# A change to a kernel

A Trainium2 kernel in Tile. Each change is traced through the code before it is run; then its result is given, and at the end why.

## The inputs

From the reference program:

~~~python
D_MODEL = 1024
BATCH = 1
SEQ = 1024
DEPTH = 1
DEC_BATCH = 8
DEC_SEQ = 8
PAST_LEN = 8192
PAGE_SIZE = 128
HEAD_DIM = 64
D_MIX = D_MODEL
D_A = D_MIX // 2
A_GROUPS = D_A // HEAD_DIM
CHUNK = 128
N_HEADS = (D_MIX - D_A) // HEAD_DIM
D_B = N_HEADS * HEAD_DIM
N_KV = 2
GQA = N_HEADS // N_KV
KV_COLS = N_KV * HEAD_DIM
CMP_BLOCK = 32
CMP_STRIDE = 16
CMP_RATIO = CMP_BLOCK // CMP_STRIDE
CMP_HIDDEN = 128
SLC_BLOCK = 64
TOP_N = 16
WINDOW = 512
ROPE_THETA = 10000.0
EPS = 1e-6
Q_BLOCK = 64
WIN_QBLOCK = 128
SCALE = HEAD_DIM ** -0.5
NEG = -1e30
FORCE = 1e9
D_IN = 3 * D_A + D_B + 6 * KV_COLS + 3 * N_HEADS + D_B
kernel_name = 'hymba_gmlp_nsa_decode_step'
_drawn_inputs = setup_inputs
def setup_inputs(seed: int = 0) -> dict:
    key = jax.random.key(seed)
    ks = jax.random.split(key, 17)
    n_pages = PAST_LEN // PAGE_SIZE
    n_used = DEC_BATCH * n_pages
    n_phys = n_used + max(1, n_used // 4)
    win_buf = min(WINDOW, PAST_LEN)
    def nrm(k, shape, scale):
        return jax.random.normal(k, shape, jnp.float32) * scale
    perm = jax.random.permutation(ks[4], n_phys)
    return {
        'x_prompt': nrm(ks[0], (BATCH, SEQ, D_MODEL), 1.0),
        'x_sample': nrm(ks[1], (DEC_BATCH, DEC_SEQ, D_MODEL), 1.0),
        'cache_kv': nrm(ks[2], (DEPTH, n_phys, PAGE_SIZE, 4, N_KV, HEAD_DIM), 1.0),
        'state_win': nrm(ks[3], (DEPTH, DEC_BATCH, win_buf, 2, N_KV, HEAD_DIM), 1.0),
        'page_table': perm[:n_used].reshape(DEC_BATCH, n_pages).astype(jnp.int32),
        'norm_g': 1.0 + nrm(ks[5], (DEPTH, D_MODEL), 0.02),
        'w_in': nrm(ks[6], (DEPTH, D_MODEL, D_IN), D_MODEL ** -0.5),
        'ln_g': 1.0 + nrm(ks[7], (DEPTH, D_A), 0.02),
        'ln_b': nrm(ks[8], (DEPTH, D_A), 0.02),
        'w_s': nrm(ks[9], (DEPTH, A_GROUPS, CHUNK, CHUNK), CHUNK ** -0.5),
        'b_s': 1.0 + nrm(ks[10], (DEPTH, A_GROUPS, CHUNK), 0.1),
        'cmp_pos': nrm(ks[11], (DEPTH, 2, CMP_BLOCK, HEAD_DIM), 0.1),
        'w_cmp1': nrm(ks[12], (DEPTH, 2, CMP_BLOCK * HEAD_DIM, CMP_HIDDEN), (CMP_BLOCK * HEAD_DIM) ** -0.5),
        'b_cmp1': nrm(ks[13], (DEPTH, 2, CMP_HIDDEN), 0.02),
        'w_cmp2': nrm(ks[14], (DEPTH, 2, CMP_HIDDEN, HEAD_DIM), CMP_HIDDEN ** -0.5),
        'w_out': nrm(ks[15], (DEPTH, D_MIX, D_MODEL), D_MIX ** -0.5),
        'final_g': 1.0 + nrm(ks[16], (D_MODEL,), 0.02),
    }
def setup_inputs(seed=0):
    import zlib
    import numpy as np
    out = dict(_drawn_inputs(seed))
    spreads = {}
    factors = {'cache_kv': 4.104,
     'ln_g': 2.831,
     'ln_b': 2.957,
     'cmp_pos': 5.563,
     'b_cmp1': 8.0,
     'final_g': 2.854}
    for name, (base, spread) in spreads.items():
        noise = np.random.default_rng([zlib.crc32(name.encode()), seed]).standard_normal(out[name].shape)
        drawn = base * np.exp(spread * noise) if base else spread * noise
        out[name] = __import__('jax').numpy.asarray(drawn.astype(out[name].dtype))
    for name, factor in factors.items():
        out[name] = (out[name] * factor).astype(out[name].dtype)
    return out
~~~

## The kernel

This version passes the check below. Parts that the changes do not touch are left out, as marked.

~~~python
from contextlib import ExitStack
import numpy as np
import concourse.bass as bass
import concourse.tile as tile
from concourse import mybir
from concourse.masks import make_identity
from concourse._compat import with_exitstack
F32 = mybir.dt.float32
F32R = mybir.dt.float32r
BF16 = mybir.dt.bfloat16
I32 = mybir.dt.int32
AF = mybir.ActivationFunctionType
ALU = mybir.AluOpType
AX = mybir.AxisListType
PSUM = bass.MemoryType.PSUM
DRAM = bass.MemoryType.DRAM
P = 128
SEQ = 1024
NS = 64
NB = 8
TD = 8
T = NS + SEQ
NT = 9
DM = 1024
KC = DM // P
DA = 512
HD = 64
PAST = 8192
EPS = 1e-6
NEG = -1e30
SCALE = 0.125
# ... lines 32 to 37 stand in the diff
    LAG = 0.1
    def __init__(self):
        self.t = {"PE": 0.0, "ACT": 0.0, "DVE": 0.0, "POOL": 0.0, "DMA": 0.0}
        self.busy = 0.0
        self.written, self.used, self.home, self.turn = {}, {}, {}, {}
# ... lines 43 to 45 left out
    def place(self, ap, pool, tag, bufs):
        k = self.turn.get((pool, tag), 0)
        self.turn[pool, tag] = k + 1
        home = self.home[self.name(ap)] = (pool, tag, k % bufs)
        self.used.setdefault(home, {})
    def free(self, pool, tag, bufs, ahead=0):
        return max(self.used.get((pool, tag, (self.turn.get((pool, tag), 0) + ahead) % bufs), {}).values(), default=0.0)
    def ready(self, ap):
        return self.written.get(self.name(ap), 0.0)
    def issue(self, eng, took, outs, ins, after=0.0):
# ... lines 56 to 66 left out
class Timed:
    def __init__(self, engine, name, clock):
        self.engine, self.label, self.clock, self.table = engine, name, clock, None
    def __getattr__(self, op):
        fn = getattr(self.engine, op)
# ... lines 72 to 85 left out
    def cost(self, op, out, ins, args, kw, outs):
# ... lines 87 to 100 left out
        if self.label == "ACT":
# ... lines 102 to 104 left out
            fn = args[2] if len(args) > 2 else None
# ... lines 106 to 111 left out
        self.pool, self.label, self.bufs, self.clock, self.count = pool, name, bufs, clock, {}
    def tile(self, shape, dtype, name, tag=None, bufs=None):
        kw = {k: v for k, v in (("tag", tag), ("bufs", bufs)) if v is not None}
        ap = self.pool.tile(shape, dtype, name=name, **kw)
        self.count[tag or name] = bufs or self.bufs
        self.clock.place(ap, self.label, tag or name, bufs or self.bufs)
        return ap
    def free(self, tag, ahead=0):
# ... lines 120 to 128 left out
):
    nc = tc.nc
    clock = Clock()
    V, A, G, TE, SY = (Timed(e, n, clock) for e, n in ((nc.vector, "DVE"), (nc.scalar, "ACT"), (nc.gpsimd, "POOL"),
                                                       (nc.tensor, "PE"), (nc.sync, "SP")))
    def pool(es, name, bufs=1, space=None, side=None):
        kw = {} if space is None else {"space": space}
        if side is not None:
            kw["side"] = side
        if space is not DRAM:
            kw["reuse_waits"] = "tile"
        return Pool(es.enter_context(tc.tile_pool(name=name, bufs=bufs, **kw)), name, bufs, clock)
# ... lines 141 to 144 left out
    dram = pool(ctx, "dram", 1, DRAM)
# ... lines 146 to 151 left out
    cp = pool(ctx, "cp")
    ident = cp.tile([P, P], F32, name="ident")
    make_identity(nc, ident)
    pers = pool(ctx, "pers")
    vn = pers.tile([P, NT, 256], F32, name="vn")
    gates = pers.tile([P, NT, 24], F32, name="gates")
    V.memset(gates[:, 0, :], 0.0)
# ... lines 159 to 165 stand in the diff
        pxT = pool(es, "pxT")
        puz = pool(es, "puz")
        pws = [pool(es, "pw0"), pool(es, "pw1")][::-1]
        praw = pool(es, "praw", 2)
        pk1 = pool(es, "pk1")
        ptmp = pool(es, "ptmp", 2)
        psA = pool(es, "psA", 4, PSUM)
        psT = pool(es, "psT", 4, PSUM)
        xh0 = pxT.tile([P, KC, NS + T], F32R, name="xh")
        xh = xh0[:, :, NS:]
        xl = pxT.tile([P, KC, T], F32R, name="xl")
        def rstd_of(ms):
            a, b, c = (ptmp.tile([P, NT], F32, name=f"rs{i}", tag=f"rs{i}", bufs=4)[:, :ms.shape[1]] for i in range(3))
            V.tensor_scalar(a, ms, EPS, None, op0=ALU.add)
# ... lines 180 to 182 left out
        def newton(a, b, c):
            V.tensor_tensor(b, c, c, op=ALU.mult)
            V.tensor_tensor(b, b, a, op=ALU.mult)
            V.tensor_scalar(b, b, -0.5, 1.5, op0=ALU.mult, op1=ALU.add)
            V.tensor_tensor(c, c, b, op=ALU.mult)
            return c
        def load_w(c0, n, perm=None):
# ... lines 190 to 193 left out
        def load_raw(c0, n, perm=None, low=(V, V)):
# ... lines 195 to 199 left out
            for half in range(2):
                raw = praw.tile([P, 4, 280], F32, name="wraw", tag="wraw")
# ... lines 202 to 214 left out
        def proj_tok(w, n, evac, tiles=(1, 2, 3, 4, 5, 6, 7, 8, 0)):
            wh, wl = w
            for t in tiles:
                c0, m = tok_cols(t)
# ... lines 219 to 234 left out
        with ExitStack() as es2:
            px = pool(es2, "px", 2)
# ... lines 237 to 244 left out
            X = {}
# ... lines 246 to 253 left out
            def square(t):
                n, (xt, cuts) = tok_cols(t)[1], X[t]
                sq = px.tile([P, DM], BF16, name="sq", tag="sq", bufs=1)
                for i, cs in enumerate(cuts):
                    A.activation(sq[:n, cs], xt[:n, cs], AF.Square, scale=1.0 / 32,
                                 accum_out=ss2 if i else ss[:n, t:t + 1])
            def root_a(t):
                rs = [ptmp.tile([P, NT], F32, name=f"rs{i}", tag=f"rs{i}", bufs=4)[:, :1] for i in range(3)]
# ... lines 262 to 265 left out
            def root_b(t):
                rs = X[t][2]
# ... lines 268 to 302 left out
            turn = (1, 2, 3, 4, 5, 6, 7, 8, 0)
            with tc.manual_schedule(engines={mybir.EngineType.PE, mybir.EngineType.Activation, mybir.EngineType.DVE}):
# ... lines 305 to 319 left out
                for i, t in enumerate(turn):
# ... lines 321 to 333 left out
                    if i == 1:
                        w_v0 = load_raw(C_V, 256, low=(G, G))
# ... lines 336 to 340 left out
            with tc.high_priority(-3000):
                onb = px.tile([P, 9], F32, name="onb", bufs=1)
                SY.dma_start(onb[:, 8:9], c_gather[:, 8:9])
                for q in range(4):
                    for m in range(4):
                        r0 = 32 * q + 8 * m
                        SY.dma_start(onb[r0:r0 + 8, 0:8],
                                     c_gather[32 * q:32 * q + 32, 0:8].rearrange("(n m) k -> m n k", m=4)[m])
                ptb = px.tile([P, P, 4], I32, name="ptb", tag="sq", bufs=1)
                SY.dma_start(ptb.rearrange("p a b -> p (a b)"),
# ... lines 351 to 364 stand in the diff
        late = pool(es, "late")
        aT = pk1.tile([P, 4, T], F32, name="aT")
        cosB = late.tile([P, NT, 64], F32, name="cosB")
        sinB = late.tile([P, NT, 64], F32, name="sinB")
# ... lines 369 to 374 left out
        SY.dma_start(lngB, ln_g[0:1, :].to_broadcast([P, 512]))
        SY.dma_start(lnbB, ln_b[0:1, :].to_broadcast([P, 512]))
# ... lines 377 to 381 left out
        for g in range(8):
            SY.dma_start(bsB[(g % 2) * 64:(g % 2) * 64 + 64, g // 2, :], b_s[0, g:g + 1, :].to_broadcast([64, P]))
        es3 = es.enter_context(ExitStack())
# ... lines 385 to 401 left out
        def ln_mix(t):
            c0, n = tok_cols(t)
# ... lines 404 to 496 left out
                st = ptmp.tile([P, 6], F32, name="st", tag="st")
# ... lines 498 to 507 left out
        for p_ in range(4):
# ... lines 509 to 529 left out
        def ev_q(i):
            def f(cb, t0, n, acc):
# ... lines 532 to 542 left out
                for j, x in ((0, q), (1, r)):
                    SY.dma_start(q_scr[j, :, g, t0:t0 + n], x)
                    if t0 == 0:
                        V.tensor_copy(qsT[:, j, g, :], x[:, 0:NS])
# ... lines 547 to 556 left out
        def ev_zb(i):
            def f(cb, t0, n, acc):
                s = puz.tile([P, 364], F32, name="uz", tag="uz", bufs=3)
                A.activation(s[:, :n], acc[:, :n], AF.Silu)
                SY.dma_start(b_scr[:, 2 * i + cb, t0:t0 + n], s[:, :n])
            return f
        w_zb1 = load_w(0, 256, perm=[(C_ZB + h * 256 + g * 64, 64) for g in (2, 3) for h in (0, 1)])
        proj_col(w_zb0, 2, ev_zb(0))
        proj_col(w_zb1, 2, ev_zb(1))
# ... lines 566 to 576 stand in the diff
    zlast = pers2.tile([P, 4, P], F32, name="zlast")
    def keys_T(kv_t, kt):
        pk = psP.tile([P, 4, P], F32, name="pk3", tag="p")
        for i in range(4):
            TE.transpose(pk[:, i, :], kv_t[:, i, 0:P], ident)
        A.copy(kt, pk.rearrange("p a t -> p (a t)"))
        return kt
    def probs_T(Pt, n, pT, copy=None):
        m = Pt.shape[1] // n
        pp_ = psP.tile([P, 4, P], F32, name="pp3", tag="p")
        for i in range(m):
            TE.transpose(pp_[:n, i, :], Pt[:, i * n:i * n + n], ident)
        (copy or V.tensor_copy)(pT[:n, :m], pp_[:n, :m])
        return [pT[:n, i, :] for i in range(m)]
    def weighted(o, pTs, vals, first, last):
        for i, pT in enumerate(pTs):
            for r in range(4):
                TE.matmul(o[r * 32:r * 32 + 32, :], pT[:, r * 32:r * 32 + 32],
                          vals[r // 2][i][:, (r % 2) * 64:(r % 2) * 64 + 64],
                          start=(first and i == 0), stop=(last and i == len(pTs) - 1), tile_position=(0, r * 32))
    with ExitStack() as es:
# ... lines 598 to 617 left out
        expm = c2.tile([P, P], F32, name="expm")
        rows = cache_kv.rearrange("l n t (c k) h d -> (l n t c) (k h d)", c=2)
# ... lines 620 to 673 left out
        for h in range(2):
            hs = slice(h * 64, h * 64 + 64)
# ... lines 676 to 710 left out
        def window(p_):
            st = st_w[:, p_]
            kvw = pt2.tile([P, 2, 4, 256], F32, name="kvw", tag="G", bufs=1)
            kvt, kts = [kvw[:, b2] for b2 in range(2)], []
# ... lines 715 to 720 left out
            for b2 in range(2):
                yield [kvw], [tp]
                kts.append(keys_T(kvt[b2], pat.tile([P, 512], F32, name="ktw", tag="WT", bufs=2)))
# ... lines 724 to 729 left out
            ps = psP.tile([P, 512], F32, name="psw", tag="p")
# ... lines 731 to 747 left out
            for k in range(2):
                A.activation(Sn[:, k * NS:k * NS + NS], Sn[:, k * NS:k * NS + NS], AF.Exp, bias=st[:, 2, k:k + 1],
                             accum_out=st[:, 1, k:k + 1])
# ... lines 751 to 761 left out
        def pair_tail(p_, G2, kcT, vc):
# ... lines 763 to 782 left out
            ps = psP.tile([P, 512], F32, name="ps", tag="p")
# ... lines 784 to 806 left out
            for cc in range(4):
                for r in range(4):
                    TE.matmul(po[r * 32:r * 32 + 32, :64], pcT[:, cc, r * 32:r * 32 + 32],
                              vc[r // 2][:, cc, (r % 2) * 64:(r % 2) * 64 + 64],
                              start=(cc == 0), stop=(cc == 3), tile_position=(0, r * 32))
            yield [po], []
            V.tensor_scalar(ocmp[:, p_, :], po[:, :64], gs[:, p_, 0:1], None, op0=ALU.mult)
        def selection():
            yield [imp], []
            scores = pt2.tile([P, 512], F32, name="scores", tag="pc", bufs=1)
            sc, sd, selb, m8 = (scores[:, i * 136:i * 136 + (136 if i < 3 else 16)] for i in range(4))
# ... lines 818 to 820 left out
            V.reduce_sum(sc[:, 1:127], imp[:, 5:509].rearrange("p (j a) -> p j a", a=4), axis=AX.X)
            V.tensor_tensor(sc[:, 1:127], sc[:, 1:127], imp[:, 4:508].rearrange("p (j a) -> p j a", a=4)[:, :, 0],
                            op=ALU.add)
            V.max(m8[:, 0:8], sc)
            V.match_replace(sd, m8[:, 0:8], sc, -3e38)
            V.max(m8[:, 8:16], sd)
            V.match_replace(sc, m8[:, 8:16], sd, -3e38)
            V.tensor_scalar(selb, sc, -1e37, NEG, op0=ALU.is_ge, op1=ALU.mult)
            for p_ in range(4):
# ... lines 830 to 842 stand in the diff
            Rt, U = {}, {}
            def load(n):
                R = Rt[n] = pr.tile([P, 4, 512], F32, name="R", tag="R")
                G.indirect_dma_start(R.rearrange("p j e -> p (j e)"), None, fours,
                                     bass.IndirectOffsetOnAxis(idx[:, n:n + 1], axis=0))
# ... lines 848 to 858 left out
            def product(qi, acc, kv_, j):
                Uv = U[qi, kv_].rearrange("p j (h b) n -> p j b h n", h=2)
                for db in range(2):
                    for r_ in range(2):
                        TE.matmul(acc[:, kv_], w1[:, 2 * kv_ + r_, 2 * j + db, :], Uv[:, j, db, :, r_:r_ + 128],
# ... lines 864 to 898 left out
                        G2 = pt2.tile([P, 2, 2, 512], F32, name="G", tag="G", bufs=1)
# ... lines 900 to 909 left out
        def prompt_attention():
# ... lines 911 to 923 left out
            def prep_split(Q):
                Q["qh"] = pq.tile([P, 8, P], F32R, name="qh", tag="qh", bufs=1)
                Q["ql"] = pqa.tile([P, 8, P], F32R, name="ql", tag="ql", bufs=1)
                for hf in range(2):
                    hs = slice(hf * 4, hf * 4 + 4)
                    A.copy(Q["qh"][:, hs], Q["qr"][:, hs])
                    V.tensor_tensor(Q["ql"][:, hs], Q["qr"][:, hs], Q["qh"][:, hs].bitcast(F32), op=ALU.subtract)
            class Cmp:
# ... lines 932 to 935 left out
                def scores(self, h):
# ... lines 937 to 940 left out
                    ps = psS.tile([P, 512], F32, name="psc", tag="s")
# ... lines 942 to 961 left out
                def turn(self, half):
                    if half == 0:
                        return
                    pp_ = psP.tile([P, 4, P], F32, name="ppc", tag="p")
# ... lines 966 to 978 left out
            class Att:
# ... lines 980 to 985 left out
                    self.st = pat.tile([P, 3, 2, 2], F32, name="st", tag="st", bufs=6)
# ... lines 987 to 989 left out
                def scores(self, h):
                    Q, br, st, chunks = self.Q, self.br, self.st, self.chunks
                    gh, Px, neg, masks = self.g * 2 + h, [], st[:, 0, h, 0:1], caus.rearrange("p a k -> p (a k)")
                    for ci, (x0, n) in enumerate(chunks):
                        ps = psS.tile([P, 512], F32, name="ps", tag="s")
# ... lines 995 to 1001 left out
                        if far or diag:
                            V.tensor_tensor_reduce(out=pe_[:, :n], in0=ps[:, :n],
                                                   in1=masks[:, :n] if far else masks[:, 640 - n:], op0=ALU.add, op1=ALU.max,
                                                   scale=1.0, scalar=-3e38, accum_out=m)
# ... lines 1006 to 1040 left out
                def turn(self, half):
                    for ci, h in self.units(half):
                        n = self.chunks[ci][1]
                        pp_ = psP.tile([P, 4, P], F32, name="ppp", tag="p")
                        for a in range(n // P):
                            TE.transpose(pp_[:, a, :], self.Ps[h][ci][:, a * P:(a + 1) * P], ident)
                        pT = pat.tile([P, 4, P], F32, name="pT", tag="PT", bufs=4)
# ... lines 1048 to 1069 left out
            steps = [(n, g, br) for n in range(8) for g, br in [(None, None)] + [(g, br) for g in range(4) for br in range(2)]]
# ... lines 1071 to 1126 left out
        with tc.manual_schedule(engines={mybir.EngineType.PE, mybir.EngineType.Activation, mybir.EngineType.DVE}):
# ... lines 1128 to 1132 left out
            while streams or later:
# ... lines 1134 to 1138 left out
                    need.pop("end", None)
                t = clock.t["PE"]
                at_ = {k: when(n) for k, n in need.items()}
                behind = sorted(streams, key=lambda k: did[k] / total[k])
                order_ = [k for k in ["end"] + behind if k in need and at_[k] <= t - (0.0 if k == "cmp" else 0.3)]
# ... lines 1144 to 1158 stand in the diff
        woh = pwo2.tile([P, KC, DM], F32R, name="woh")
        raws, wol = [], []
        zbs = c3.tile([P, 4, NS], F32, name="zbs")
        mts = c3.tile([P, KC, NS], F32, name="mts")
        zero = c3.tile([P, 24], F32, name="zero")
        G.memset(zero, 0.0)
        both = c3.tile([P, P], F32, name="both")
        for hf in range(2):
            V.tensor_tensor(both[:, hf * 64:hf * 64 + 64], ident[:, 0:64], ident[:, 64:P], op=ALU.add)
        todo = {}
        def at(step, fn):
            todo.setdefault(step, []).append(fn)
        def big(name):
# ... lines 1172 to 1178 stand in the diff
            else:
                for h in range(2):
                    r0 = DA + h * 256 + (k - 4) * 64
                    SY.dma_start(raw[h * 64:h * 64 + 64], w_out[0, r0:r0 + 64, :])
# ... lines 1183 to 1189 stand in the diff
            (V if k % 2 else V).tensor_tensor(wol[k], raw, woh[:, k].bitcast(F32), op=ALU.subtract)
        def rsqrt(y, x, t):
            V.tensor_scalar(t.bitcast(I32), x.bitcast(I32), 1, None, op0=ALU.logical_shift_right)
            V.tensor_scalar(y.bitcast(I32), t.bitcast(I32), -1.0, float(0x5f3759df), op0=ALU.mult, op1=ALU.add)
            for three in (3.0, 12.0, 768.0):
                V.tensor_scalar(t, x, y, y, op0=ALU.mult, op1=ALU.mult)
                V.tensor_scalar(y, t, three, y, op0=ALU.subtract, op1=ALU.mult)
        class OutTile:
            def __init__(self, t):
# ... lines 1199 to 1205 stand in the diff
                self.mh = p3b.tile([P, 64 + KC * P], F32R, name="mh", tag="mh")[:, :KC * P].rearrange(
                    "p (k t) -> p k t", t=P)
                A.copy(self.mh, self.mt)
            def low(self):
                self.ml = p3b.tile([P, 64 + KC * P], F32R, name="ml", tag="ml")[:, :KC * P].rearrange(
                    "p (k t) -> p k t", t=P)
                V.tensor_tensor(self.ml, self.mt, self.mh.bitcast(F32), op=ALU.subtract)
# ... lines 1213 to 1215 left out
            def product(self, i):
                hf, i = divmod(i, 3 * KC)
                if i == 0:
                    self.acc = psC.tile([P, 512], F32, name="yacc", tag="a", bufs=2)
                k, c = divmod(i, 3)
                mm, ww = ((self.mh, woh[:, k]), (self.mh, wol[k]), (self.ml, woh[:, k]))[c]
                TE.matmul(self.acc, mm[:, k], ww[:, hf * 512:hf * 512 + 512], start=(i == 0),
                          stop=(i == 3 * KC - 1))
            def add(self, hf, acc):
                x = self.xt[:, hf * 512:hf * 512 + 512]
                V.tensor_tensor(x, x, acc, op=ALU.add)
            def square(self):
                junk = p3b.tile([P, DM], BF16, name="junk", tag="junk", bufs=1)
                self.ss = p3b.tile([P, 4], F32, name="ss3", tag="ss3")
                A.activation(junk, self.xt, AF.Square, accum_out=self.ss[:, 0:1])
            def root(self, total=None):
                ss = self.ss
                V.tensor_scalar(ss[:, 1:2], ss[:, 0:1] if total is None else total, 1.0 / DM, EPS, op0=ALU.mult,
                                op1=ALU.add)
# ... lines 1235 to 1240 left out
        class SampleTile(OutTile):
            def __init__(self):
                self.mt = mts
            def zero(self):
                self.wh = p3b.tile([P, 64 + KC * P], F32R, name="mhs", tag="mh")
                self.wl = p3b.tile([P, 64 + KC * P], F32R, name="mls", tag="ml")
                self.mh, self.ml = (w[:, 64:].rearrange("p (k t) -> p k t", t=P)[:, :, 0:64] for w in (self.wh, self.wl))
                for w in (self.wh, self.wl):
                    G.tensor_copy(w[:, 0:64], zero[:, 0:1].to_broadcast([P, 64]))
                    G.tensor_copy(w[:, 64:].rearrange("p (k t) -> p k t", t=P)[:, :, 64:P],
                                  zero[:, None, 0:1].to_broadcast([P, KC, 64]))
            def residual(self):
                xf = pkv[1].tile([P, 2, 512], F32, name="xf", tag="kv")
                self.xt, self.fg = xf[:, 0], xf[:, 1]
                for hf in range(2):
                    hs, cs = slice(hf * 64, hf * 64 + 64), slice(hf * 512, hf * 512 + 512)
                    SY.dma_start(self.xt[hs], x_sample.rearrange("b t d -> (b t) d")[:, cs])
                    SY.dma_start(self.fg[hs], final_g.rearrange("(o d) -> o d", o=1)[:, cs].to_broadcast([NS, 512]))
            def split(self, ks):
                A.copy(self.mh[:, ks], mts[:, ks])
                V.tensor_tensor(self.ml[:, ks], mts[:, ks], self.mh[:, ks].bitcast(F32), op=ALU.subtract)
            def product(self, i):
                if i == 0:
                    self.acc = psC.tile([P, 512], F32, name="yaccs", tag="a", bufs=2)
                j, k = divmod(i, 3 * KC // 2)
                c, k = divmod(k, KC // 2)
                k += j * KC // 2
                mm, ww = ((self.wh, woh[:, k]), (self.wh, wol[k]), (self.wl, woh[:, k]))[c]
                for hf in range(2):
                    c0 = k * P + 64 - hf * 64
                    TE.matmul(self.acc, mm[:, c0:c0 + P], ww[:, hf * 512:hf * 512 + 512],
                              start=(i == 0 and hf == 0), stop=(i == 3 * KC - 1 and hf == 1))
            def finish(self):
                xt, fg = self.xt, self.fg
                junk = p3b.tile([P, DM], BF16, name="junk", tag="junk", bufs=1)
                ss = p3b.tile([P, 4], F32, name="ss3", tag="ss3")
                rs = p3b.tile([P, 4], F32, name="rs3", tag="ss3")
                for i in range(2):
                    cs = slice(i * 256, i * 256 + 256)
                    V.tensor_tensor(xt[:, cs], xt[:, cs], self.acc[:, cs], op=ALU.add)
                    A.activation(junk[:, cs], xt[:, cs], AF.Square, scale=1.0 / 32, accum_out=ss[:, i:i + 1])
                tot = psP.tile([P, 512], F32, name="tot", tag="p")
                for i in range(2):
                    TE.matmul(tot[:, 0:1], both, ss[:, i:i + 1], start=(i == 0), stop=(i == 1))
                G.tensor_tensor(xt, xt, fg, op=ALU.mult)
                V.tensor_scalar(rs[:, 0:1], tot[:, 0:1], EPS, None, op0=ALU.add)
                V.reciprocal(rs[:, 1:2], rs[:, 0:1])
                A.activation(rs[:, 2:3], rs[:, 1:2], AF.Sqrt)
                V.tensor_scalar(rs[:, 1:2], rs[:, 0:1], rs[:, 2:3], rs[:, 2:3], op0=ALU.mult, op1=ALU.mult)
                V.tensor_scalar(rs[:, 3:4], rs[:, 1:2], 3.0, rs[:, 2:3], op0=ALU.subtract, op1=ALU.mult)
                V.tensor_scalar(xt, xt, rs[:, 3:4], -0.5, op0=ALU.mult, op1=ALU.mult)
                SY.dma_start(y_sample.rearrange("b t (h c) -> h (b t) c", h=2), xt)
        steps = [(p_, e) for p_ in range(4) for e in range(8)]
        taken = []
# ... lines 1295 to 1368 stand in the diff
            A.activation(st[:, 2, 0:17], st[:, 0, 0:17], AF.Exp, bias=st[:, 3, 0:1])
        def join_b(C):
            st, sw = C["st"], st_w[:, C["p"]]
            V.tensor_copy(st[:, 1, 16:17], sw[:, 1, 0:1])
            V.tensor_tensor(st[:, 0, 0:17], st[:, 1, 0:17], st[:, 2, 0:17], op=ALU.mult)
            V.reduce_sum(sw[:, 1, 0:1], st[:, 0, 0:17], axis=AX.X)
            V.tensor_scalar(sw[:, 1], sw[:, 1], 1.0, None, op0=ALU.max)
            V.reciprocal(sw[:, 0], sw[:, 1])
            V.tensor_tensor(sw[:, 0], sw[:, 0], gs[:, C["p"], 1:3], op=ALU.mult)
            V.tensor_scalar(st[:, 2, 0:17], st[:, 2, 0:17], sw[:, 0, 0:1], None, op0=ALU.mult)
        def join_b2(C):
            part, st = C["part"], C["st"]
            V.tensor_tensor(part, part, st[:, 2, 0:16].unsqueeze(2).to_broadcast([P, 16, 64]), op=ALU.mult)
        def join_b3(C):
            p_, st, part, sw = C["p"], C["st"], C["part"], st_w[:, C["p"]]
            oj = p3.tile([P, 64], F32, name="oj", tag="oj")
            V.reduce_sum(oj, part.rearrange("p s d -> p d s"), axis=AX.X)
            V.scalar_tensor_tensor(oj, part_w[:, p_, 0], st[:, 2, 16:17], oj, op0=ALU.mult, op1=ALU.add)
            V.scalar_tensor_tensor(oj, part_w[:, p_, 1], sw[:, 0, 1:2], oj, op0=ALU.mult, op1=ALU.add)
            V.tensor_tensor(oj, oj, ocmp[:, p_, :], op=ALU.add)
            C["oj"] = oj
        def join_c(C):
            p_ = C["p"]
            pt_ = psP.tile([P, 4, P], F32, name="ptf3", tag="p")
            for h in range(2):
                hs = slice(h * 64, h * 64 + 64)
                TE.matmul(pt_[hs, 0, :], C["oj"], ident, start=True, stop=True)
            for h in range(2):
                hs = slice(h * 64, h * 64 + 64)
                for b2 in range(2):
                    ts_ = slice((2 * p_ + b2) * TD, (2 * p_ + b2) * TD + TD)
# ... lines 1400 to 1406 stand in the diff
        prods += [(sample, i) for i in range(3 * KC // 2)]
        late = 3 * KC + 3 * KC // 2
        when = [first + q * (n_steps - first) // (len(prods) - late) if q < len(prods) - late else n_steps + 1
                for q in range(len(prods))]
        for o, t in zip(tiles, range(len(tiles))):
            b0, b1_, b2_ = (when[prods.index((o, i))] for i in (0, 23, 47))
            if t:
                at(b0 - 3, o.load)
            at(max(b0 - 2, 0), o.high)
            at(max(b0 - 1, 0), o.low)
            at(max(b0 - 1, 0), o.residual)
            at(b1_ + 1, lambda o=o: o.add(0, o.acc0))
            at(b2_ + 1, lambda o=o: o.add(1, o.acc))
            at(b2_ + 2, o.square)
            at(b2_ + 3, o.root)
            at(b2_ + 4, o.norm)
        at(n_steps - 1, sample.residual)
        at(when[prods.index((tiles[-1], 0))], sample.zero)
        at(when[prods.index((tiles[-1], 0))] + 1, lambda: sample.split(slice(0, KC // 2)))
        pos = [0]
        def products(step, share):
            due = [q for q in range(pos[0], len(prods)) if when[q] <= step]
            m = int(round(len(due) * share))
            for q in due[:m]:
                o, i = prods[q]
                o.product(i)
# ... lines 1433 to 1451 stand in the diff
        at(1, lambda: SY.dma_start(b_scr[:, :, NS + order[-1] * P:NS + order[-1] * P + P], zlast))
        at(1, lambda: SY.dma_start(zbs, b_scr[:, :, 0:NS]))
# ... lines 1454 to 1468 stand in the diff
                    if f == 7:
# ... lines 1470 to 1489 stand in the diff
            for fn in (join_b, join_b2, join_b3):
                fn(Cs[3])
            products(n_steps + 1, 0.8)
            join_c(Cs[3])
            products(n_steps + 1, 1.0)
            sample.split(slice(KC // 2, KC))
            table = p3b.tile([P, 1], F32, name="table3", bufs=1)
            V.memset(table, 1.0)
            A.activation(table, table, AF.Sqrt)
            for i in range(3 * KC // 2, 3 * KC):
                sample.product(i)
            for i in sorted(todo):
                for fn in todo[i]:
                    fn()
            sample.finish()
_INS = ['x_prompt', 'x_sample', 'cache_kv', 'state_win', 'page_table', 'norm_g', 'w_in', 'ln_g', 'ln_b',
# ... lines 1506 to 1539 left out
def kernel(**inputs):
# ... lines 1541 to 1546 left out
    for name, a in given.items():
        arrays[f"in_{name}_dram"] = a
        args.append(nc.dram_tensor(f"in_{name}_dram", a.shape, mybir.dt.from_np(a.dtype), kind="ExternalInput").ap())
    for i, (shape, dtype) in enumerate(_OUTS):
        dt = mybir.dt.from_np(np.dtype(dtype))
        args.append(nc.dram_tensor(f"out_{i}_dram", shape, dt, kind="ExternalOutput").ap())
# ... lines 1553 to 1556 left out
~~~

## The check

Each version is built for the chip and then run in the instruction-level simulator with its race detector on. The run must end, and the outputs must be finite and agree with the reference within bounds. A version can fail by a data race, a semaphore race, a deadlock, NaN or inf, wrong values, a read of memory that it has not written, or a refusal by the build. The simulator fills memory that was never written with NaN and refuses most reads of bytes that still belong to an earlier tile. Tile gives a tile its slot at its first write; tiles of one tag take their slots in the order in which the code first writes them, while other ready work may be reordered; a deadlock over slots is found when the kernel is built.

## Change 1, to the kernel above

~~~diff
--- before.py
+++ after.py
@@ -32,6 +32,7 @@
 C_U, C_V, C_ZA, C_Q, C_KV, C_G, C_ZB = 0, 512, 1024, 1536, 2048, 2816, 2840
 D_IN = 3352
 TGRP = [(0, 364), (364, 362), (726, 362)]
+BY_POOL = ((1, 0), (0, 2), (0, 3))
 def tok_cols(t):
     return (0, NS) if t == 0 else (NS + P * (t - 1), P)
 class Clock:
@@ -159,7 +160,7 @@
     qsT = pers.tile([P, 2, 4, NS], F32, name="qsT")
     idx = pers.tile([P, P], I32, name="idx")
     pgt = pers.tile([NB, 64], I32, name="pgt")
-    idx3 = pers.tile([P, 64, 3], I32, name="idx3")
+    idx3 = pers.tile([P, 3, 16, 4], I32, name="idx3")
     gs = pers.tile([P, 4, 3], F32, name="gs")
     ks_nat = pers.tile([NS, 256], F32, name="ks_nat")
     with ExitStack() as es:
@@ -351,14 +352,28 @@
                              page_table.rearrange("(o b) n -> o (b n)", o=1).to_broadcast([P, NB * 64]))
                 ptf = px.tile([P, P, 4], F32, name="ptf", bufs=1)
                 V.tensor_copy(ptf, ptb)
-                pg = px.tile([P, P], F32, name="pg", bufs=1)
+                pg = px.tile([P, P], F32, name="pg", bufs=2)
                 V.tensor_scalar(pg, ptf[:, :, 0], onb[:, 0:1], None, op0=ALU.mult)
                 for i in range(1, 4):
                     V.scalar_tensor_tensor(pg, ptf[:, :, i], onb[:, i:i + 1], pg, op0=ALU.mult, op1=ALU.add)
-                for m, c in ((0, 3), (1, 6), (2, 7)):
-                    V.tensor_scalar(idx3[:, :, m].rearrange("p (a e) -> p a e", e=16),
-                                    ptf.rearrange("p (a b e) i -> p a b e i", b=2, e=16)[:, :, c // 4, :, c % 4],
-                                    256.0, onb[:, 8:9], op0=ALU.mult, op1=ALU.add)
+                one = px.tile([P, 32], F32, name="one", bufs=1)
+                SY.dma_start(one, c_sumg)
+                hot = px.tile([P, 8], F32, name="hot", bufs=1)
+                V.reduce_sum(hot[:, 0:4], one.rearrange("p (i k) -> p i k", k=8), axis=AX.X)
+                V.tensor_scalar(hot[:, 4:5], onb[:, 8:9], 4.0, -3.0, op0=ALU.mult, op1=ALU.add)
+                for k in range(1, 4):
+                    V.scalar_tensor_tensor(hot[:, 4:5], hot[:, k:k + 1], -256.0 * k, hot[:, 4:5], op0=ALU.mult, op1=ALU.add)
+                for j in range(1, 4):
+                    V.tensor_scalar(hot[:, 4 + j:5 + j], hot[:, 4:5], 2.0 * j, None, op0=ALU.add)
+                pg3 = px.tile([P, P], F32, name="pg3", tag="pg", bufs=2)
+                V.tensor_scalar(pg3, ptf[:, :, 0], hot[:, 0:1], None, op0=ALU.mult)
+                for i in range(1, 4):
+                    V.scalar_tensor_tensor(pg3, ptf[:, :, i], hot[:, i:i + 1], pg3, op0=ALU.mult, op1=ALU.add)
+                for m, (b2, e) in enumerate(BY_POOL):
+                    for j in range(4):
+                        V.tensor_scalar(idx3[:, m, :, j].rearrange("p (a e) -> p a e", e=4),
+                                        pg3.rearrange("p (a b e r) -> p a b e r", b=2, e=4, r=4)[:, :, b2, :, e],
+                                        256.0, hot[:, 4 + j:5 + j], op0=ALU.mult, op1=ALU.add)
                 row4 = px.tile([P, 1], F32, name="row4", bufs=1)
                 V.tensor_scalar(row4, onb[:, 4:5], 0.125, None, op0=ALU.mult)
                 V.tensor_scalar(idx, pg, 32.0, row4, op0=ALU.mult, op1=ALU.add)
@@ -566,11 +581,12 @@
     pers2 = pool(ctx, "pers2")
     ocmp = pers2.tile([P, 4, 64], F32, name="ocmp")
     qb = pers2.tile([P, 2, NB, 64], F32, name="qb")
-    biasb = qsT.rearrange("p i g n -> p (i g n)").rearrange("p (h a j) -> p h a j", h=2, a=4)
-    psC = pool(ctx, "psC", 1, PSUM)
-    psS = pool(ctx, "psS", 2, PSUM)
-    psO = pool(ctx, "psO", 1, PSUM)
-    psP = pool(ctx, "psP", 3, PSUM)
+    biasb = qsT.rearrange("p i g n -> p (i g n)").rearrange("p (a j) -> p a j", a=4)
+    es2 = ExitStack()
+    psC = pool(es2, "psC", 1, PSUM)
+    psS = pool(es2, "psS", 2, PSUM)
+    psO = pool(es2, "psO", 1, PSUM)
+    psP = pool(es2, "psP", 3, PSUM)
     knT = pers2.tile([P, 2, NS], F32, name="knT")
     part_w = pers2.tile([P, 4, 2, 64], F32, name="part_w")
     st_w = pers2.tile([P, 4, 3, 2], F32, name="st_w")
@@ -830,13 +846,8 @@
                 yield [scores], [(psC, "a", 0)]
                 pb_ = psC.tile([P, 512], F32, name="pb3", tag="a", bufs=2)
                 rs = slice(32 * p_, 32 * p_ + 32)
-                for h in range(2):
-                    for k in range(4):
-                        par, b2 = divmod(k, 2)
-                        TE.matmul(pb_[32 * k:32 * k + 32, h * 64:h * 64 + 64], expm[rs, b2 * 64 + h * 32:b2 * 64 + h * 32 + 32],
-                                  selb[rs, :P].rearrange("p (e c k) -> p c e k", c=2, k=8)[:, par],
-                                  start=True, stop=True, tile_position=(32 * p_, 32 * k))
-                (A.copy if p_ % 2 else V.tensor_copy)(biasb[:, :, p_, :], pb_[:, :P].rearrange("p (h j) -> p h j", h=2))
+                TE.matmul(pb_[:, :P], expm[rs], selb[rs, :P], start=True, stop=True)
+                (A.copy if p_ % 2 else V.tensor_copy)(biasb[:, p_, :], pb_[:, :P])
         quarters = [(b, i) for b in range(NB) for i in range(4)]
         later = []
         def sample_compress():
@@ -1144,15 +1155,20 @@
                 k = order_[0] if order_ else min(at_, key=at_.get)
                 clock.t["PE"] = max(t, at_[k])
                 advance(k)
+    es2.close()
     with ExitStack() as es:
+        psC = pool(es, "psC3", 1, PSUM)
+        psK = pool(es, "psK", 1, PSUM)
+        psO = pool(es, "psO3", 1, PSUM)
+        psP = pool(es, "psP3", 1, PSUM)
         pwo = pool(es, "pwo")
         pwo1 = pool(es, "pwo1")
         p3 = pool(es, "p3", 2)
         p3b = pool(es, "p3b", 2)
         c3 = pool(es, "c3")
-        pkv = [pool(es, "pkv0", 4)]
+        pkv = [pool(es, "pkv0", 5)]
         pbig = [pool(es, "pbig0")]
-        pkv.append(pool(es, "pkv1", 8))
+        pkv.append(pool(es, "pkv1", 11))
         pwo2 = pool(es, "pwo2", side="right")
         pbig.append(pool(es, "pbig1", side="right"))
         fgB = p3b.tile([P, DM], F32, name="fgB", bufs=1)
@@ -1172,7 +1188,10 @@
             pbig.reverse()
             return pbig[0].tile([P, DM], F32, name=name, tag="big")
         def wo_load(k):
-            raw = pwo.tile([P, DM], F32, name="wor", tag="wo", bufs=KC)
+            if k < KC - 1:
+                raw = pwo.tile([P, DM], F32, name="wor", tag="wo", bufs=KC - 1)
+            else:
+                raw = pkv[1].tile([P, DM], F32, name="wor7", tag="kv")
             raws.append(raw)
             if k < 4:
                 SY.dma_start(raw, w_out[0, k * P:(k + 1) * P, :])
@@ -1183,7 +1202,7 @@
         def wo_split(k):
             raw = raws[k]
             if k:
-                wol.append(pwo.tile([P, DM], F32R, name="wol", tag="wo", bufs=KC))
+                wol.append(pwo.tile([P, DM], F32R, name="wol", tag="wo", bufs=KC - 1))
             else:
                 wol.append(pwo1.tile([P, DM], F32R, name="wol0"))
             (A.copy if k % 2 else V.tensor_copy)(woh[:, k], raw)
@@ -1199,7 +1218,7 @@
                 self.t = t
             def load(self):
                 c0 = NS + (self.t - 1) * P
-                self.mt = p3b.tile([P, KC, P], F32, name="mt", tag="mt", bufs=1)
+                self.mt = pkv[1].tile([P, KC, P], F32, name="mt", tag="kv")
                 SY.dma_start(self.mt[:, 0:4], a_scr[:, :, c0:c0 + P])
                 SY.dma_start(self.mt[:, 4:8], b_scr[:, :, c0:c0 + P])
             def high(self):
@@ -1295,74 +1314,85 @@
         def load(p_, e):
             tiles = []
             for b2 in range(2):
-                b = 2 * p_ + b2
-                kv_t = pkv[len(taken) % 12 >= 4].tile([P, 4, 256], F32, name="kv", tag="kv")
+                b, c0 = 2 * p_ + b2, e * 4
+                kv_t = pkv[len(taken) % 16 < 11].tile([P, 4, 256], F32, name="kv", tag="kv")
                 taken.append(b)
-                c0, n = e * 4, 3 - b2
-                _, pages = nc.values_load_multi_w_load_instructions(
-                    pgt[b:b + 1, c0:c0 + n], engines=[mybir.EngineType.SP], min_val=0,
-                    max_val=cache_kv.shape[1] - 1,
-                    skip_runtime_bounds_check_because="page_table holds indices of physical pages")
-                for i in range(n):
-                    SY.dma_start(kv_t[:, i, :], cache_kv[0, bass.DynSlice(pages[i], 1), :, 2:4]
-                                 .rearrange("o t c h d -> (o t) (c h d)"))
-                for i in range(n, 4):
-                    m = 0 if b2 == 0 else i - 1
-                    G.indirect_dma_start(kv_t[:, i, :], None, rows,
-                                         bass.IndirectOffsetOnAxis(idx3[:, p_ * 16 + e, m:m + 1], axis=0))
+                if (b2, e % 4) in BY_POOL:
+                    for j in range(4):
+                        k = p_ * 4 + e // 4
+                        G.indirect_dma_start(kv_t[:, j, :], None, rows, bass.IndirectOffsetOnAxis(
+                            idx3[:, BY_POOL.index((b2, e % 4)), k, j:j + 1], axis=0))
+                else:
+                    _, pages = nc.values_load_multi_w_load_instructions(
+                        pgt[b:b + 1, c0:c0 + 4], engines=[mybir.EngineType.SP], min_val=0,
+                        max_val=cache_kv.shape[1] - 1,
+                        skip_runtime_bounds_check_because="page_table holds indices of physical pages")
+                    for i in range(4):
+                        SY.dma_start(kv_t[32 * i:32 * i + 32], cache_kv[0, bass.DynSlice(pages[i], 1), :, 2:4]
+                                     .rearrange("o (s j) c h d -> (o s) j (c h d)", j=4))
                 tiles.append(kv_t)
             return tiles
         Cs = [{"p": p_} for p_ in range(4)]
+        qr3 = p3.tile([P, 4, NB, 32], F32, name="qr3", bufs=1)
+        def queries():
+            for a in range(4):
+                for c in range(4):
+                    h, e = c // 2, (A.copy, G.tensor_copy, A.copy, V.tensor_copy)[c]
+                    e(qr3[32 * a:32 * a + 32, c], qb[32 * c:32 * c + 32, 1, :, 32 * h:32 * h + 32])
+        ktb = [vn.rearrange("p t e -> p (t e)")[:, x:x + 1024].rearrange("p (c r k) -> p c r k", r=2, k=P)
+               for x in (0, 1024)]
         def start_pair(C):
             C["part"] = p3.tile([P, 16, 64], F32, name="part", tag="part", bufs=1)
             C["st"] = p3.tile([P, 4, 18], F32, name="st3", tag="st3")
-            C["sh"] = p3.tile([P, 2, 3, 8], F32, name="sh3", tag="sh3")
-        def step_a(C, e, kts):
-            p_, Sx, sh = C["p"], [], C["sh"]
-            ps = [psS.tile([P, 512], F32, name="pss", tag="s") for h in range(2)]
-            for k in range(4):
-                for h in range(2):
-                    hs = slice(h * 64, h * 64 + 64)
-                    TE.matmul(ps[h][32 * k:32 * k + 32, :], qb[hs, 1, 2 * p_ + k % 2, h * 32:h * 32 + 32], kts[k][hs, :],
-                              start=True, stop=True, tile_position=(h * 64, 32 * k))
-            for h in range(2):
+        def step_k(kvt):
+            for k, kv_t in enumerate(kvt):
+                r, b2 = divmod(k, 2)
+                V.transpose(ktb[b2].rearrange("p c r (s j) -> p r j c s", j=4)[:, r],
+                            kv_t[:, :, 0:P].rearrange("p j (c d) -> p j c d", d=32))
+        def step_a(C, e):
+            p_, st, Sx = C["p"], C["st"], []
+            ps = psK.tile([P, 4, 512], F32, name="pss", tag="s")
+            for dh in range(2):
+                for a in range(4):
+                    for r in range(4):
+                        b2, h = divmod(r, 2)
+                        sl = slice(32 * a, 32 * a + 32)
+                        TE.matmul(ps[32 * r:32 * r + 32, a, 0:256], qr3[sl, 2 * h + dh, 2 * p_ + b2, :],
+                                  ktb[b2][sl, 2 * h + dh].rearrange("p r k -> p (r k)"), start=(dh == 0), stop=(dh == 1),
+                                  tile_position=(32 * a, 32 * r))
+            for r in range(2):
+                x = 2 * e + r
                 Sx.append(p3.tile([P, 512], F32, name="Sx", tag="S"))
                 V.tensor_tensor_reduce(
-                    out=Sx[h].rearrange("p (a k) -> p a k", k=64), in0=ps[h].rearrange("p (a k) -> p a k", k=64),
-                    in1=biasb[:, h, p_, e * 8:e * 8 + 8].unsqueeze(2).to_broadcast([P, 8, 64]),
-                    op0=ALU.add, op1=ALU.max, scale=1.0, scalar=-3e38, accum_out=sh[:, h, 0, e:e + 1])
-                V.tensor_scalar(sh[:, h, 2, e:e + 1], sh[:, h, 0, e:e + 1], -1.0, None, op0=ALU.mult)
+                    out=Sx[r].rearrange("p (a i k) -> p a i k", a=4, k=64),
+                    in0=ps[:, :, r * P:r * P + P].rearrange("p a (i k) -> p a i k", k=64),
+                    in1=biasb[:, p_, x * 8:x * 8 + 8].rearrange("p (a i) -> p a i", i=2).unsqueeze(3)
+                    .to_broadcast([P, 4, 2, 64]),
+                    op0=ALU.add, op1=ALU.max, scale=1.0, scalar=-3e38, accum_out=st[:, 0, x:x + 1])
+                V.tensor_scalar(st[:, 2, x:x + 1], st[:, 0, x:x + 1], -1.0, None, op0=ALU.mult)
             return Sx
         def exps(C, e, Sx):
-            sh = C["sh"]
-            for h in range(2):
-                A.activation(Sx[h], Sx[h], AF.Exp, bias=sh[:, h, 2, e:e + 1], accum_out=sh[:, h, 1, e:e + 1])
+            st = C["st"]
+            for r in range(2):
+                x = 2 * e + r
+                A.activation(Sx[r], Sx[r], AF.Exp, bias=st[:, 2, x:x + 1], accum_out=st[:, 1, x:x + 1])
         def step_b(Sx):
-            return [probs_T(Sx[h], P, p3.tile([P, 4, P], F32, name="pT3", tag="pT3", bufs=3), A.copy) for h in range(2)]
+            pT = p3.tile([P, 4, P], F32, name="pT3", tag="pT3", bufs=3)
+            pp_ = psP.tile([P, 4, P], F32, name="pp3", tag="p")
+            for j in range(4):
+                TE.transpose(pp_[:, j, :], Sx.rearrange("p (n j) -> p j n", j=4)[:, j], ident)
+            A.copy(pT, pp_)
+            return [pT[:, j, :] for j in range(4)]
         def step_c(C, e, pTs, kvt):
-            for par in range(2):
-                x = 2 * e + par
+            for r in range(2):
+                x = 2 * e + r
+                vals = [[kvt[2 * r + b2][:, j, P:2 * P] for j in range(4)] for b2 in range(2)]
                 if x % 8 == 0:
                     C["o"] = psO.tile([P, 512], F32, name="o3", tag="o")
-                o = C["o"][:, (x % 8) * 64:(x % 8) * 64 + 64]
-                for i in range(4):
-                    for r in range(4):
-                        b2, h = divmod(r, 2)
-                        k = 2 * par + b2
-                        TE.matmul(o[r * 32:r * 32 + 32, :], pTs[h][i][:, 32 * k:32 * k + 32],
-                                  kvt[k][:, i, P + h * 64:P + h * 64 + 64], start=(i == 0), stop=(i == 3),
-                                  tile_position=(0, r * 32))
+                weighted(C["o"][:, (x % 8) * 64:(x % 8) * 64 + 64], pTs[r], vals, True, True)
             if e % 4 == 3:
                 V.tensor_copy(C["part"][:, 2 * e - 6:2 * e + 2], C["o"].rearrange("p (s d) -> p s d", d=64))
-        def by_rows(C):
-            for h in range(2):
-                for k in range(4):
-                    par, b2 = divmod(k, 2)
-                    r = 2 * b2 + h
-                    A.copy(C["st"][32 * r:32 * r + 32, 0:2, 0:16].rearrange("p i (e c) -> p i c e", c=2)[:, :, par],
-                           C["sh"][32 * k:32 * k + 32, h, 0:2, :])
         def join_a(C):
-            by_rows(C)
             st, sw = C["st"], st_w[:, C["p"]]
             V.tensor_copy(st[:, 0, 16:17], sw[:, 0, 0:1])
             V.tensor_reduce(st[:, 3, 0:1], st[:, 0, 0:17], axis=AX.X, op=ALU.max, negate=True)
@@ -1400,7 +1430,7 @@
                     r_ = b2 * 64 + h * 32
                     V.tensor_tensor(mts[hs, 4:8, ts_], pt_[hs, 0, r_:r_ + 32].rearrange("p (g t) -> p g t", t=TD),
                                     zbs[hs, :, ts_], op=ALU.mult)
-        n_steps, ahead, first = len(steps), 2, 1
+        n_steps, ahead, first = len(steps), 3, 1
         tiles = [OutTile(t) for t in range(1, NT)]
         sample = SampleTile()
         prods = [(o, i) for o in tiles for i in range(6 * KC)]
@@ -1433,19 +1463,18 @@
                 if i == 3 * KC - 1 and o is not sample:
                     o.acc0 = o.acc
             pos[0] += m
-        def step_k(i, k):
-            return keys_T(kvs_[i][k], p3.tile([P, 512], F32, name="kt3", tag="kt3", bufs=4))
         def load2(i):
             p_, e = steps[i]
             return load(p_, 2 * e) + load(p_, 2 * e + 1)
-        kvs_, ca, cb = {}, {}, {}
-        kvs_[0] = load2(0)
+        kvs_, cb = {}, {}
+        for i in range(2):
+            kvs_[i] = load2(i)
         for k in range(KC):
             wo_load(k)
         for i, ks in enumerate(((2, 3, 4), (5, 6, 7))):
             for k in ks:
                 at(i, lambda k=k: wo_split(k))
-        for i in range(1, ahead):
+        for i in range(2, ahead):
             kvs_[i] = load2(i)
         for o in tiles[:1]:
             o.load()
@@ -1454,15 +1483,16 @@
         at(1, lambda: SY.dma_start(mts[:, 0:4, :], a_scr[:, :, 0:NS]))
         at(1, lambda: SY.dma_start(fgB, final_g.rearrange("(o d) -> o d", o=1).to_broadcast([P, DM])))
         with tc.manual_schedule(engines={mybir.EngineType.PE, mybir.EngineType.Activation, mybir.EngineType.DVE}):
+            queries()
+            step_k(kvs_[0])
             for k in range(2):
                 wo_split(k)
-            kts = [step_k(0, k) for k in range(4)]
             for i in range(n_steps + 1):
                 if i < n_steps:
                     p_, e = steps[i]
                     if e == 0:
                         start_pair(Cs[p_])
-                    Sx = step_a(Cs[p_], e, kts)
+                    Sx = step_a(Cs[p_], e)
                 if i:
                     q_, f = steps[i - 1]
                     step_c(Cs[q_], f, cb.pop(i - 1), kvs_.pop(i - 1))
@@ -1470,20 +1500,22 @@
                         join_a(Cs[q_])
                         if q_ < 3:
                             for k, fn in enumerate((join_b, join_b2, join_b3)):
-                                at(i + 1 + k, lambda q_=q_, fn=fn: fn(Cs[q_]))
-                            at(i + 5, lambda q_=q_: join_c(Cs[q_]))
+                                at(i + k, lambda q_=q_, fn=fn: fn(Cs[q_]))
+                            at(i + 3, lambda q_=q_: join_c(Cs[q_]))
                 if i + ahead < n_steps:
                     kvs_[i + ahead] = load2(i + ahead)
-                products(i, 0.25)
                 if i < n_steps:
                     exps(Cs[p_], e, Sx)
-                if i + 1 < n_steps:
-                    kts = [step_k(i + 1, k) for k in range(4)]
                 products(i, 0.4)
                 if i < n_steps:
-                    cb[i] = step_b(Sx)
+                    cb[i] = [step_b(Sx[0])]
+                products(i, 0.4)
+                if i < n_steps:
+                    cb[i].append(step_b(Sx[1]))
                 for fn in todo.pop(i, []):
                     fn()
+                if i + 1 < n_steps:
+                    step_k(kvs_[i + 1])
                 products(i, 1.0)
             for fn in todo.pop(n_steps + 1, []):
                 fn()
~~~

### Trace

1. The diff, in order.
 - `BY_POOL` is added. `idx3` becomes [P,3,16,4].
 - `pg` gets bufs=2, `pg3` shares its tag, and `one` and `hot` are new in `px`.
 - `biasb` becomes [P,4,128]. The four PSUM pools move to `es2`.
 - The selection bias becomes one matmul per pair.
 - After `es2.close()`, phase 3 opens `psC3`, `psK`, `psO3` and `psP3`. `pkv0` goes from 4 to 5 slots and `pkv1` from 8 to 11.
 - `wor7` and `mt` move into `pkv[1]`, tag "kv". The "wo" tag drops to 7 slots.
 - `load` lays keys out as [32 pages-part, 4, 256]. `qr3`, `ktb`, `step_k`, `step_a`, `step_b` and `step_c` are rewritten, and `by_rows` goes.
 - `ahead` becomes 3, the joins move earlier, and the main loop is reordered.

2. Index arithmetic. The old index was `256*page + onb[:,8]` into `rows`, whose row number is (page*128+t)*2+c, so `onb[:,8]` is 2p+1. Then `hot[:,4]` = 4(2p+1)-3 = 8p+1, less 256k for the partition group k. This leaves 8s+1 with s = p mod 32, provided `hot[:,0:4]` is one-hot in p//32. That depends on the contents of `c_sumg`, which are not printed; its 32 columns as (r, t) fit. Adding 2j gives 2(4s+j)+1, the row of token 4s+j. `pg3[p,y]` is page 4y + p//32, with y = 32a+16b+4e+r. `load` reads `idx3[:, m, p_*4+e//4, j]`, which is that same y. The largest value is about 640*256, exact in fp32. The indices agree.

3. Direct loads. Page i goes to `kv_t[32*i:32*i+32]` through "(s j)" with j=4, so partition 32i+s, column j holds token 4s+j. Both load paths give one layout.

4. Scores layout. Could `step_k` permute the keys? `V.transpose` takes each 32x32 block (s,d) in a quadrant to (d,s), and its output view sends s to key 4s+j, so `ktb` at partition 32a+d holds page a in token order. The Trainium skill's Vector engine page gives exactly such independent 32x32 blocks. `step_b` takes every fourth column starting at j, n = 32a+s, which matches the value rows in `kv_t`. The suspicion closes on `"p (n j) -> p j n"`.

5. PSUM. The `psK` tile is 4 banks, `psC` tag "a" 2, `psO` 1 and `psP` 1, so 8 in all. In `step_a` row tile a writes bank a only, and column tile r owns a quadrant. The skill's PSUM page warns that different row tiles must not meet in one bank; here they never do. Per bank and quadrant the order is dh=0 with start, then dh=1, with no other start between. No collision or lost sum appears.

6. Statistics. `st[:,2,x]` holds the negated maxima until `exps` has used them, and `join_a` overwrites it only after f == 7. `part` has one slot: pair 1's first write comes at iteration 12 (f = 3), while pair 0's `join_b3` runs at iteration 10. `pT3` has three slots: `step_c(i-1)` reads two of them before `step_b(i)` writes. These orders hold.

7. "wo" tag, 7 slots. Raws 0 to 6 fill it, and raw 7 goes to `pkv[1]`. `wol[1]` takes the slot of raw 0 once `wo_split(0)` has read it, and so on. Seven low halves end in seven slots. This tag does not block by itself.

8. "kv" tag of `pkv[1]`, 11 slots. The question is whether the new tenants fit. `pkv[len(taken) % 16 < 11]` sends taken numbers 0..10 to `pkv[1]` and 11..15 to `pkv[0]`. First writes in code order before the loop:
 - `kvs_[0]`: taken 0..3, allocations 1 to 4.
 - `kvs_[1]`: taken 4..7, allocations 5 to 8.
 - `wor7` from `wo_load(7)`: allocation 9.
 - `kvs_[2]` with `ahead` 3: taken 8, 9, 10, allocations 10, 11, 12; taken 11 goes to `pkv[0]`.
 - `tiles[0].load()`: `mt`, allocation 13.
 There are 13 allocations for 11 slots, so `mt` cannot be written until two earlier tiles of this tag are released.

9. When are they released? `wor7` is read last by `wo_split(7)`. It is registered through `enumerate(((2, 3, 4), (5, 6, 7)))` as `at(1, ...)`, so it runs in iteration 1. Each of the four tiles of `kvs_[0]` is read for its values in `step_c(Cs[0], 0, ...)`, which the loop reaches under `if i:` at i = 1. `kvs_[1]` and `kvs_[2]` are read later still. Nothing of the tag is released in iteration 0.

10. When is `mt` needed? `when[0]` is `first` = 1, so b0 = 1 for the first tile. `at(max(b0 - 2, 0), o.high)` and `at(max(b0 - 1, 0), o.low)` both land in iteration 0. `high` is `A.copy(self.mh, self.mt)`, and `low` is a V subtract that reads `mt` and `mh`. Both run in `todo.pop(0, [])`.

11. Could PE still reach `step_c(0)` and free slots? The loop is under `manual_schedule` for PE, Activation and DVE, so each follows code order. In iteration 1 PE issues `step_a(1)` before `step_c(0)`. `step_a(1)` reads `ktb`, written by `step_k(kvs_[1])` on V. That call stands after `todo.pop(0)` in iteration 0, behind `o.low` on V. The circle is:
 - `o.low` waits for `mt`;
 - the `mt` load waits for a slot;
 - the slot waits for `step_c(0)` or `wo_split(7)`;
 - `step_c(0)` waits behind `step_a(1)`;
 - `step_a(1)` waits for `step_k(1)`;
 - `step_k(1)` waits behind `o.low`.
 `wo_split(7)` also sits after iteration 0 on V. No edge of the circle depends on timing or on which freed slot is chosen.

12. Does the spare room in `pkv0` help? Before the loop it holds only taken 11, so four of its slots stand free there, but `mt` and `wor7` name `pkv[1]` explicitly. In the version before, `mt` had its own tag "mt" in `p3b`, and raw 7 had an eighth "wo" slot, so neither competed with the keys.

13. Remaining places. `qr3` copies 32-partition blocks between quadrants on three engines before `step_k(kvs_[0])`, and `qb` is filled earlier. The `expm[rs]` matmul has K=32 and no tile position; how the builder derives one is not printed. These are only possible faults, and would matter only if the slots could be served.

14. Weighing. The layouts, indices and banks hold on the printed lines. The slot demand of 13 against 11 before any release is certain on every schedule that keeps the manual order, and it closes a cycle through PE and V. The forecast is a deadlock over slots of the "kv" tag in `pkv1`, reported while the kernel is built.

Verdict before the run: it deadlocks (chance of passing: 6 in 100).

### Result

The version deadlocked.

~~~text
DeadlockException: Deadlock detected!
Tile xo_12805 (needed by I-12806, InstDMACopy from kernel.py::85) is waiting for a slot of tag 'big' of pool 'pbig0' (bufs=1); all of that tag's slots are held by xo_11466.
Tile kv_10631 (needed by I-10641, InstDMACopy from kernel.py::85) is waiting for a slot of tag 'kv' (without tag= or offset=, a tile's tag is its name) of pool 'pkv1' (bufs=11); all of that tag's slots are held by kv_10475, kv_10489, kv_10502, kv_10516, kv_10530, kv_10543, kv_10557, kv_10570, kv_10604, kv_10618, wor7_10601.
Tile xo_12126 (needed by I-12127, InstDMACopy from kernel.py::85) is waiting for a slot of tag 'big' of pool 'pbig1' (bufs=1); all of that tag's slots are held by xo_10805.
If the tiles on a line above must be live at the same time, raise bufs= for their tag or give some of them another tag.
  line 1585, in kernel: with tile.TileContext(nc) as tc:
~~~

## Trying a fix

Steps 8 to 11 hold: in `pkv1`, ten keys and `wor7_10601` hold 11 slots. `kv_10631`, the twelfth allocation, waits, and the first `mt` queues behind it. `mt` must precede `kvs_[2]`, whose keys can wait; this needs no space. The `xo` lines are downstream.

~~~diff
--- before.py
+++ after.py
@@ -1475,8 +1475,8 @@
             for k in ks:
                 at(i, lambda k=k: wo_split(k))
+        for o in tiles[:1]:
+            o.load()
         for i in range(2, ahead):
             kvs_[i] = load2(i)
-        for o in tiles[:1]:
-            o.load()
         at(1, lambda: SY.dma_start(b_scr[:, :, NS + order[-1] * P:NS + order[-1] * P + P], zlast))
         at(1, lambda: SY.dma_start(zbs, b_scr[:, :, 0:NS]))
~~~

Eight keys, `wor7` and `mt` take ten slots, and one key of `kvs_[2]` the eleventh. `o.low` in iteration 0 frees the next; `step_c(0)` and `wo_split(7)` serve the rest before `step_k(kvs_[2])`. Later `mt` tiles, first at iteration 2, wait for `step_c` of iteration 3 and precede `high`, and the key they delay still has two iterations. The remaining risk is a fault that the deadlock hid in the new transposes, index contents or the `expm[rs]` matmul. Chance of passing: 75 in 100.

The patched version passed the check.

The run confirms that loading `mt` before `kvs_[2]` cures the deadlock, with the `xo` lines untouched; the patched version was not run on a chip. It gives up some prefetch: by the count, the last two keys of `kvs_[2]` in `pkv1` now wait for a release. In the forecast, "still has two iterations" holds from the key's load in iteration 3; once `o.low` of iteration 4 frees its slot, one remains.

## Why change 1 failed

The rule, from the task: a tile gets its slot at its first write, and tiles of one tag are first written in code order. A full tag therefore makes the next tile wait, and every later one behind it, however soon that one is read.

In the kernel before, `mt` had its own tag in `p3b` and raw 7 an eighth `wo` slot, so neither stood in the queue of the keys.

On a chip. The build stops while the instructions are being ordered, so no program exists and nothing reaches a chip.

The trace in hindsight. The forecast was right. Steps 8 to 11 decided it: 13 first writes against 11 slots, then the circle through V and PE. The message confirms step 8's order up to allocation 12, with `wor7` ninth; that `mt` comes next is read from the code.

Step 2 rested on `c_sumg`, whose contents are not printed, and step 13 left the `expm[rs]` matmul open. The patched version changes neither and passed, which settles both as far as the simulator goes.

To carry over. When a change moves tiles into a tag that other loads already rotate through, count first writes in code order up to the first release, and check whether a tile past the last slot is read, on an in-order engine, before the work that makes that release.
